# A change to a kernel

A Trainium2 kernel in Tile. Each change is traced through the code before it is run; then its result is given, and at the end why.

## The inputs

From the reference program:

~~~python
D_MODEL = 1024
BATCH = 1
SEQ = 1024
DEPTH = 2
N_MIXERS = 2
D_TOK = 3 * D_MODEL // 4
D_MEM = D_MODEL - D_TOK
HG_EXPAND = 128
HG_HEADS = D_TOK // HG_EXPAND
HG_VDIM = D_TOK // HG_HEADS
HG_CHUNK = 64
GM_CHUNK = 128
GM_GROUPS = 6
GM_GDIM = D_TOK // GM_GROUPS
MEM_LEN = 256
MEM_HEADS = 4
MEM_HDIM = D_MEM // MEM_HEADS
D_FF = -(-8 * D_MODEL // (3 * 256)) * 256
N_A = (DEPTH + 1) // 2
N_B = DEPTH // 2
EPS = 1e-6
kernel_name = "hybrid_hgrn2_gmlp_memxattn"
_first_inputs = setup_inputs
_narrow_inputs = setup_inputs
_drawn_inputs = setup_inputs
def setup_inputs(seed: int = 0) -> dict:
    key = jax.random.key(seed)
    ks = jax.random.split(key, 20)
    f32 = jnp.float32
    def nrm(k, shape, s):
        return jax.random.normal(k, shape, f32) * s
    return {
        "x": nrm(ks[0], (BATCH, SEQ, D_MODEL), 1.0),
        "mem": nrm(ks[1], (BATCH, MEM_LEN, D_MODEL), 1.0),
        "mix_norm": 1.0 + nrm(ks[2], (DEPTH, D_MODEL), 0.02),
        "mem_norm": 1.0 + nrm(ks[3], (DEPTH, D_MODEL), 0.02),
        "w_mem_kv": nrm(ks[4], (DEPTH, D_MODEL, 2 * D_MEM), D_MODEL ** -0.5),
        "w_out": nrm(ks[5], (DEPTH, D_TOK + D_MEM, D_MODEL), (D_TOK + D_MEM) ** -0.5),
        "hg_w_in": nrm(ks[6], (N_A, D_MODEL, 4 * D_TOK + D_MEM), D_MODEL ** -0.5),
        "hg_lb": nrm(ks[7], (DEPTH + 1, D_TOK), 0.5),
        "hg_onorm": 1.0 + nrm(ks[8], (N_A, D_TOK), 0.02),
        "gm_w_in": nrm(ks[9], (N_B, D_MODEL, 2 * D_TOK + D_MEM), D_MODEL ** -0.5),
        "gm_ln_g": 1.0 + nrm(ks[10], (N_B, D_TOK), 0.02),
        "gm_ln_b": nrm(ks[11], (N_B, D_TOK), 0.02),
        "gm_ws": nrm(ks[12], (N_B, GM_GROUPS, GM_CHUNK, GM_CHUNK), GM_CHUNK ** -0.5),
        "gm_bs": 1.0 + nrm(ks[13], (N_B, GM_GROUPS, GM_CHUNK), 0.02),
        "ffn_norm": 1.0 + nrm(ks[14], (DEPTH, D_MODEL), 0.02),
        "w_ffn_in": nrm(ks[15], (DEPTH, D_MODEL, 2 * D_FF), D_MODEL ** -0.5),
        "w_ffn_out": nrm(ks[16], (DEPTH, D_FF, D_MODEL), D_FF ** -0.5),
        "final_norm": 1.0 + nrm(ks[17], (D_MODEL,), 0.02),
    }
def setup_inputs(seed=0):
    import zlib
    import numpy as np
    out = dict(_first_inputs(seed))
    spreads = {}
    factors = {'mem_norm': 8.0,
     'hg_onorm': 5.107,
     'gm_ln_g': 8.0,
     'gm_ln_b': 8.0,
     'gm_bs': 6.528,
     'ffn_norm': 2.962,
     'final_norm': 2.87}
    for name, (base, spread) in spreads.items():
        noise = np.random.default_rng([zlib.crc32(name.encode()), seed]).standard_normal(out[name].shape)
        drawn = base * np.exp(spread * noise) if base else spread * noise
        out[name] = __import__('jax').numpy.asarray(drawn.astype(out[name].dtype))
    for name, factor in factors.items():
        out[name] = (out[name] * factor).astype(out[name].dtype)
    return out
def setup_inputs(seed=0):
    out = dict(_narrow_inputs(seed))
    wider = {'gm_ln_g': 8.31, 'gm_ln_b': 8.3, 'gm_bs': 6.9, 'final_norm': 3.23}
    for name, times in wider.items():
        mean = out[name].mean()
        out[name] = (mean + times * (out[name] - mean)).astype(out[name].dtype)
    return out
def setup_inputs(seed=0):
    import zlib
    import numpy as np
    out = dict(_drawn_inputs(seed))
    spreads = {}
    factors = {}
    for name, (base, spread) in spreads.items():
        noise = np.random.default_rng([zlib.crc32(name.encode()), seed]).standard_normal(out[name].shape)
        drawn = base * np.exp(spread * noise) if base else spread * noise
        out[name] = __import__('jax').numpy.asarray(drawn.astype(out[name].dtype))
    for name, factor in factors.items():
        out[name] = (out[name] * factor).astype(out[name].dtype)
    return out
~~~

## The kernel

This version passes the check below. Parts that the changes do not touch are left out, as marked.

~~~python
from contextlib import ExitStack
import numpy as np
import concourse.bass as bass
import concourse.tile as tile
from concourse import mybir
from concourse._compat import with_exitstack
F32 = mybir.dt.float32
F32R = mybir.dt.float32r
U8 = mybir.dt.uint8
AF = mybir.ActivationFunctionType
ALU = mybir.AluOpType
AX = mybir.AxisListType
P = 128
D = 1024
S = 1024
HALF = 512
KB = D // P
D_TOK = 768
D_MEM = 256
HEADS = 6
M = 256
F_BLOCKS = 22
D_FF = F_BLOCKS * P
EPS = 1e-6
LEVELS = 7
MASKED = 5
MAIN_AHEAD = 2
LN_EXP_SET = 6
MEM_TAGS = [
    [[("f", 2)], [("q", 2)]] * 2,
    [[("k", 1)], [("pr", 4), ("pts", 2)], [("n", 14), ("n", 14)], [("pr", 4), ("pts", 2)]],
]
BESIDE = [
    [("head", 1), ("gate", 0)],
    [("head", 2), ("values", 1)],
    [("head", 3), ("gate", 1)],
    [("head", 4), ("values", 2)],
    [("head", 5), ("gate", 2)],
    [("gate", 3), ("gate", 4), ("gate", 5)],
]
ATT_STEPS = {1: 3, 3: 3, 5: 2, 6: 2, 7: 2}
MIX_STEPS = 15
AHEAD_STEP = 9
C_MIX, C_MEMN, C_FFN, C_FIN, C_ON, C_LNG, C_LNB, C_LB = 0, 16, 32, 48, 56, 62, 68, 74
N_COLS = 92
U_KV = [0, 4]
U_V0 = 8
U_HEAD = 14
U_QM = [32, 40]
U_V1 = 34
U_U = 42
U_WO = [48, 56]
U_FI = [64, 130]
U_FO = [108, 174]
N_UNITS = 196
@with_exitstack
def trunk(ctx: ExitStack, tc: tile.TileContext, xT, memT, wu, cols, wT, bs, ident_in, out):
    nc = tc.nc
    const = ctx.enter_context(tc.tile_pool(name="const", bufs=1))
    xp = ctx.enter_context(tc.tile_pool(name="xp", bufs=16))
    hp = ctx.enter_context(tc.tile_pool(name="hp", bufs=32))
    wp = ctx.enter_context(tc.tile_pool(name="wp", bufs=1))
    nrm = ctx.enter_context(tc.tile_pool(name="nrm", bufs=14))
    ps_mm = ctx.enter_context(tc.tile_pool(name="ps_mm", bufs=4, space=bass.MemoryType.PSUM))
    ps_sm = ctx.enter_context(tc.tile_pool(name="ps_sm", bufs=4, space=bass.MemoryType.PSUM))
    dram = ctx.enter_context(tc.tile_pool(name="dram", bufs=1, space=bass.MemoryType.DRAM))
    def mm_ps():
        return ps_mm.tile([P, HALF], F32, name="mm", tag="mm")
    def sm_ps():
        return ps_sm.tile([P, HALF], F32, name="sm", tag="sm")
    cl = const.tile([P, N_COLS], F32, name="cl")
    nc.sync.dma_start(out=cl, in_=cols)
    ones_d = const.tile([P, P], F32, name="ones_d")
    nc.vector.memset(ones_d, 1.0 / D)
    ones_v = const.tile([P, P], F32, name="ones_v")
    nc.vector.memset(ones_v, 1.0 / P)
    eps = const.tile([P, 1], F32, name="eps")
    nc.vector.memset(eps, EPS)
    gn = const.tile([P, C_LNG], F32, name="gn")
    nc.vector.tensor_scalar(gn, cl[:, :C_LNG], -0.5, None, op0=ALU.mult)
    def gain(c):
        return gn[:, c : c + 1]
    order = []
    order += [U_QM[0], U_QM[0] + 1, U_V0, U_V0 + 1]
    order += [U_KV[0] + i for i in range(4)] + [U_KV[1] + i for i in range(4)]
    order += [U_HEAD, U_HEAD + 1]
    for h in range(HEADS):
        for kind, n in BESIDE[h]:
            order += {
                "head": [U_HEAD + 3 * n, U_HEAD + 3 * n + 1],
                "gate": [U_HEAD + 3 * n + 2],
                "values": [U_V0 + 2 * n, U_V0 + 2 * n + 1],
            }[kind]
    order += [U_WO[0] + i for i in range(8)]
    order += [None]
    order += [U_V1 + i for i in range(6)] + [U_QM[1], U_QM[1] + 1] + [U_U + i for i in range(6)]
    order += [U_WO[1] + i for i in range(8)]
    order += [None]
    ready = {}
    state = {"n": 0, "fetched": 0}
    raws, elsewhere = {}, {}
    def fetch_unit():
        u = order[state["fetched"]]
        state["fetched"] += 1
        raws[u] = raw_tile()
        nc.sync.dma_start(out=raws[u], in_=wu[u])
    def load_unit():
        u = order[state["n"]]
        state["n"] += 1
        if u not in raws:
            fetch_unit()
        raw = raws.pop(u)
        halves = [raw[:, i * HALF : (i + 1) * HALF] for i in range(2)]
        ready[u] = [elsewhere[u](x) if u in elsewhere else wsplit(x) for x in halves]
    def raw_tile():
        return wp.tile([P, 1024], F32, name="raw", tag="raw", bufs=3)
    def wsplit(src):
        hi = wp.tile([P, HALF], F32R, name="wh", tag="wh", bufs=9)
        nc.scalar.copy(hi, src)
        lo = wp.tile([P, HALF], F32R, name="wl", tag="wl", bufs=9)
        nc.vector.tensor_tensor(lo, src, hi.bitcast(F32), op=ALU.subtract)
        return hi, lo
    def wcut(w, at, n=P):
        return cut(w[at // HALF], slice(at % HALF, at % HALF + n))
    def unit(u):
        while u not in ready:
            load_unit()
        at = min(order.index(u) + MAIN_AHEAD, len(order) - 1)
        while state["n"] <= at and order[state["n"]] is not None:
            load_unit()
        return ready[u]
    def split(src, pool=hp, tag="h"):
        bufs = {"bufs": 24} if tag == "e" else {}
        hi = pool.tile([P, HALF], F32R, name="hi", tag=tag, **bufs)
        nc.scalar.copy(hi, src)
        lo = pool.tile([P, HALF], F32R, name="lo", tag=tag, **bufs)
        nc.vector.tensor_tensor(lo, src, hi.bitcast(F32), op=ALU.subtract)
        return hi, lo
    def mm3(ps, a, b, first, last):
        (ah, al), (bh, bl) = a, b
        nc.tensor.matmul(ps, ah, bh, start=first, stop=False)
        nc.tensor.matmul(ps, ah, bl, start=False, stop=False)
        nc.tensor.matmul(ps, al, bh, start=False, stop=last)
    def cut(pair, sl):
        return pair[0][:, sl], pair[1][:, sl]
    def fm_unit(u, acts, kbs=range(KB), bank=mm_ps):
        steps = fm_steps(u, acts, kbs, bank)
        ps = next(steps)
        for _ in steps:
            pass
        return ps
    def fm_steps(u, acts, kbs=range(KB), bank=mm_ps):
        w = unit(u)
        ps = bank()
        kbs = list(kbs)
        for i, kb in enumerate(kbs):
            mm3(ps, wcut(w, kb * P), acts[kb], i == 0, i == len(kbs) - 1)
            yield ps
    def ntile(name):
        return nrm.tile([P, HALF], F32, name=name, tag="n")
    def load_log_tables():
        nc.scalar.add_instruction(
            mybir.InstLoadActFuncSet(name=nc.get_next_instruction_name(), act_func_set_id=LN_EXP_SET, ins=[], outs=[])
        )
    class Sum:
        def __init__(self, adder=None, n=HALF, reload=True, pool=nrm, tag="n", bufs=None):
            self.acc, self.tails, self.adder, self.n, self.reload = None, [], adder or nc.gpsimd, n, reload
            self.count = 0
            self.at = (pool, {"tag": tag} if bufs is None else {"tag": tag, "bufs": bufs})
        def add(self, src, last=False):
            if self.acc is None:
                sq = nrm.tile([P, HALF], F32, name="acc", tag="n")[:, : self.n]
            else:
                sq = self.at[0].tile([P, HALF], F32, name="sq", **self.at[1])[:, : self.n]
            square = nc.scalar.activation(sq, src, AF.Square)
            self.square = square if self.reload else None
            if self.acc is None:
                self.acc = sq
            elif last:
                self.tails.append(sq)
            else:
                self.count += 1
                (nc.vector if self.count > 5 else self.adder).tensor_tensor(self.acc, self.acc, sq, op=ALU.add)
        def rstd(self):
            ps = sm_ps()[:, : self.n]
            parts = [self.acc] + self.tails
            for i, x in enumerate(parts):
                nc.tensor.matmul(ps, ones_d, x, start=i == 0, stop=i == len(parts) - 1)
            return rsqrt(ps, self.square, self.n)
        def rstd_t(self):
            nt = self.n // P
            parts = [self.acc] + self.tails
            ps = sm_ps()[:, :nt]
            for t in range(nt):
                for i, x in enumerate(parts):
                    nc.tensor.matmul(
                        ps[:, t : t + 1], x[:, t * P : (t + 1) * P], ones_d[:, 0:1],
                        start=i == 0, stop=i == len(parts) - 1,
                    )
            return rsqrt(ps, None, nt)
        def piece(self, sl):
            r = Sum(nc.vector, sl.stop - sl.start, self.reload)
            r.acc = self.acc[:, sl]
            return r
    def spread(r, nt):
        rb = nrm.tile([P, HALF], F32, name="rb", tag="n")[:, : nt * P]
        nc.vector.tensor_copy(rb.rearrange("p (t f) -> p t f", f=P), r.unsqueeze(2).broadcast_to([P, nt, P]))
        ps = sm_ps()[:, : nt * P]
        for t in range(nt):
            nc.tensor.transpose(ps[:, t * P : (t + 1) * P], rb[:, t * P : (t + 1) * P], ident)
        return ps
    def rsqrt(ps, after, n=HALF):
        r = nrm.tile([P, HALF], F32, name="r", tag="n")[:, :n]
        a = nrm.tile([P, HALF], F32, name="a", tag="n")[:, :n]
        if after is not None:
            with tc.issue_after(after.ins):
                load_log_tables()
        nc.scalar.activation(r, ps, AF.Ln, bias=eps)
        nc.scalar.activation(r, r, AF.Exp, scale=-0.5)
        nc.vector.tensor_scalar(a, ps, EPS, None, op0=ALU.add)
        nc.vector.tensor_tensor(a, a, r, op=ALU.mult)
        nc.vector.tensor_tensor(a, a, r, op=ALU.mult)
        nc.vector.scalar_tensor_tensor(r, a, -3.0, r, op0=ALU.add, op1=ALU.mult)
        return r
    def normed(xt, r, col, kbs=range(KB)):
        return [pair for _, pair in normed_split([xt[kb] for kb in kbs], r, [col + kb for kb in kbs], lambda: ntile("hf"))]
    def normed_split(xs, r, cols, place, **where):
        res, before = [], None
        for x, c in zip(xs, cols):
            hf = place()
            nc.vector.scalar_tensor_tensor(hf, x, gain(c), r, op0=ALU.mult, op1=ALU.mult)
            if before is not None:
                res.append((before, split(before, **where)))
            before = hf
        return res + [(before, split(before, **where))]
    load_log_tables()
    xin = [[], []]
    def load_x(half, kb):
        t = xp.tile([P, HALF], F32, name="xin", tag="x")
        nc.sync.dma_start(out=t, in_=xT[kb, half])
        xin[half].append(t)
    for kb in range(KB):
        load_x(0, kb)
        if kb in (0, 1):
            raws[order[kb]] = raw_tile()
            state["fetched"] += 1
        if kb in (0, 1, 3, 4):
            part = slice(0, HALF) if kb < 2 else slice(HALF, 2 * HALF)
            u = order[kb % 3 if kb < 4 else 1]
            nc.sync.dma_start(out=raws[u][:, part], in_=wu[u][:, part])
    fetch_unit()
    ident = const.tile([P, P], F32, name="ident")
    for kb in range(KB):
        load_x(1, kb)
        if kb == 1:
            nc.sync.dma_start(out=ident, in_=ident_in)
    acts = [None, None]
    sums = [Sum(nc.vector, reload=False), Sum(nc.vector, reload=False)]
    def gained(half):
        acts[half] = []
        for kb in range(KB):
            x = xin[half][kb]
            hi = hp.tile([P, HALF], F32R, name="hi", tag="h")
            nc.scalar.activation(hi, x, AF.Copy, scale=gain(C_MIX + kb))
            lo = hp.tile([P, HALF], F32R, name="lo", tag="h")
            nc.vector.scalar_tensor_tensor(lo, x, gain(C_MIX + kb), hi.bitcast(F32), op0=ALU.mult, op1=ALU.subtract)
            acts[half].append((hi, lo))
            sums[half].add(x)
    def norms_in(half):
        rt = const.tile([P, 4], F32, name=f"rt{half}")
        nc.vector.tensor_copy(rt, sums[half].rstd_t())
        r = ntile("r")
        nc.scalar.copy(r, spread(rt, 4))
        return r, rt
    gained(0)
    def together(*chains):
        chains = list(chains)
        while chains:
            chains = [c for c in chains if next(c, chains) is not chains]
    kTs = [None, None]
    def attention(layer, pool, qm, b, half, into):
        both = [[], []]
        q, k = split(qm, nrm, "n"), kTs[layer]
        yield
        for tp in range(2):
            pss = [sm_ps() for _ in range(2)]
            for i in range(2):
                t = 2 * tp + i
                for n, (qx, kx) in enumerate(((0, 0), (0, 1), (1, 0))):
                    for j in range(2):
                        hd = slice(j * 64, j * 64 + 64)
                        nc.tensor.matmul(
                            pss[j][:, i * M : (i + 1) * M], q[qx][hd, t * P : (t + 1) * P],
                            k[kx][hd, b * M : (b + 1) * M], start=n == 0, stop=n == 2,
                        )
            yield
            for j, ps in enumerate(pss):
                st = pool.tile([P, 8], F32, name="st", tag="st", bufs=4)
                nc.vector.tensor_reduce(st[:, 0:2], ps.rearrange("p (i m) -> p i m", i=2), axis=AX.X, op=ALU.max)
                nc.vector.tensor_scalar(st[:, 2:4], st[:, 0:2], -0.125, None, op0=ALU.mult)
                pr = pool.tile([P, 2, M], F32, name="pr", tag="pr", bufs=4)
                for i in range(2):
                    nc.scalar.activation(
                        pr[:, i, :], ps[:, i * M : (i + 1) * M], AF.Exp, bias=st[:, 2 + i : 3 + i], scale=0.125,
                        accum_out=st[:, 4 + i : 5 + i],
                    )
                nc.vector.reciprocal(st[:, 6:8], st[:, 4:6])
                for i in range(2):
                    nc.vector.tensor_scalar(pr[:, i, :], pr[:, i, :], st[:, 6 + i : 7 + i], None, op0=ALU.mult)
                both[j].append(pr)
                yield
        turned = []
        for mb in range(2):
            for j in range(2):
                pt = sm_ps()
                for t in range(4):
                    nc.tensor.transpose(
                        pt[:, t * P : (t + 1) * P], both[j][t // 2][:, t % 2, mb * P : (mb + 1) * P], ident
                    )
                pts = ntile("pts") if mb else pool.tile([P, HALF], F32, name="pts", tag="pts", bufs=2)
                nc.scalar.copy(pts, pt)
                turned.append(pts)
                yield
        po = sm_ps()
        for mb in range(2):
            for j in range(2):
                nc.tensor.matmul(
                    po[j * 64 : j * 64 + 64, :], vm[layer][:, mb, b * P + j * 64 : b * P + j * 64 + 64], turned[2 * mb + j],
                    start=(mb == 0), stop=(mb == 1),
                )
        yield
        o = xp.tile([P, HALF], F32, name="mo", tag="x")
        nc.scalar.copy(o, po)
        into[half][6 + b] = o
    def out_proj(layer, ex, heads, x_old, k_order):
        hs = [[None] * KB, [None] * KB]
        for half in range(2):
# ... lines 338 to 341 left out
        LAG, EARLY = 5, 3
# ... lines 343 to 350 left out
        EARLY_AT = a_last - 2
        for n, (d, half) in enumerate(seq):
            t = xp.tile([P, HALF], F32, name="xn", tag="x")
# ... lines 354 to 367 left out
        first = normed_split(
            xn[0], ra, [C_FFN + layer * KB + kb for kb in range(KB)],
            lambda: ex.tile([P, HALF], F32, name="hfa", tag="e", bufs=24),
        )
        return xn, first, sums[1], quads
    class Quad:
        def __init__(self, layer, n, early=None):
# ... lines 375 to 379 left out
            if early is not None:
                r2 = [early.tile([P, HALF], F32, name="r2", tag="e", bufs=24) for _ in range(2)]
# ... lines 382 to 388 left out
        def second(self):
            r2 = raw_tile()
            nc.sync.dma_start(out=r2, in_=wu[self.u2])
            self.a["21"], self.a["22"] = r2[:, :HALF], r2[:, HALF:]
        def early_sums(self):
            a = self.a
            self.weights("4")
            nc.vector.tensor_tensor(a["22"], a["21"], a["22"], op=ALU.add)
            nc.vector.tensor_tensor(a["21"], a["11"], a["21"], op=ALU.subtract)
            nc.vector.tensor_tensor(a["11"], a["22"], a["11"], op=ALU.subtract)
            nc.vector.tensor_tensor(a["12"], a["12"], a["11"], op=ALU.subtract)
            a["5"], a["7"], a["6"], a["3"] = a["22"], a["21"], a["11"], a["12"]
        def sums(self):
            a = self.a
            a["7"] = ntile("s3")
            nc.vector.tensor_tensor(a["7"], a["11"], a["21"], op=ALU.subtract)
            nc.vector.tensor_tensor(a["21"], a["21"], a["22"], op=ALU.add)
            nc.vector.tensor_tensor(a["11"], a["21"], a["11"], op=ALU.subtract)
            nc.vector.tensor_tensor(a["12"], a["12"], a["11"], op=ALU.subtract)
            a["5"], a["6"], a["3"] = a["21"], a["11"], a["12"]
        def weights(self, names):
            for name in names:
                src = self.a[{"1": "11", "2": "12", "4": "22"}.get(name, name)]
                self.w[name] = split(src, self.early, "e") if name in self.apart else wsplit(src)
        def product(self, name, ps, acts, start=False):
            for i in range(4):
                (ah, al), (bh, bl) = cut(self.w[name], slice(i * P, (i + 1) * P)), acts[i]
                for k, (a, b) in enumerate(((ah, bh), (ah, bl), (al, bh))):
                    nc.tensor.matmul(
                        ps, a, b, start=start and i == 0 and k == 0, stop=i == 3 and k == 2, skip_group_check=True
                    )
        def head(self, acts):
            self.head1(acts)
            self.head2(acts)
        def head1(self, acts):
            self.b = mm_ps()
            self.product("1", self.b, acts["1"], True)
            self.c11 = ntile("c11")
            nc.scalar.copy(self.c11, self.b)
        def head2(self, acts, bank=mm_ps):
            a = bank()
            self.product("2", a, acts["2"], True)
            nc.vector.tensor_tensor(self.c11, a, self.c11, op=ALU.add)
        def step(self, name, acts, early=False):
            if name == "3":
                if early:
# ... lines 435 to 463 left out
    def ffn_in(layer, ex, xn, first, rest, quads, hd):
        col = C_FFN + layer * KB
        t = {"1": [first[i][1] for i in range(4)], "2": [first[4 + i][1] for i in range(4)]}
        def normed_b(kb):
            hf = ntile("hfb")
            nc.vector.scalar_tensor_tensor(hf, xn[1][kb], gain(col + kb), r, op0=ALU.mult, op1=ALU.mult)
            return hf
        def ready_b(name):
# ... lines 472 to 488 left out
            else:
# ... lines 490 to 494 left out
                t["4"] = [split(x, ex, "e") for x in t["4"]]
        def finish(n, q, gate):
            f = n // 2 * 2
            if gate is None:
                q.c21 = ntile("c21")
                for src, dst in ((q.b, q.c21), (q.c11, q.c11), (q.u, q.u), (q.p, q.p)):
                    nc.scalar.activation(dst, src, AF.Silu)
                return
            places = ((q.b, gate.c21, f + 1, 0), (q.c11, gate.c11, f, 0), (q.u, gate.u, f, 1), (q.p, gate.p, f + 1, 1))
            for src, g, block, half in places:
                nc.vector.tensor_tensor(g, src, g, op=ALU.mult)
                nc.sync.dma_start(out=hd[block, half], in_=g)
# ... lines 507 to 514 left out
        for _ in range(2):
# ... lines 516 to 532 left out
        gate = early[2]
# ... lines 534 to 544 left out
    def ffn_out(layer, ex, xn, hd, done):
        FH = F_BLOCKS // 2
        LOADS, OPS, CUT = 6, 2, 4
# ... lines 548 to 550 left out
        raw, w, h = {}, {}, {}
        sub = lambda o, a, b: nc.vector.tensor_tensor(o, a, b, op=ALU.subtract)
        def hidden(f, half, pool):
            x = pool.tile([P, HALF], F32, name="hid", **({"tag": "h"} if pool is hp else {"tag": "e", "bufs": 24}))
            nc.sync.dma_start(out=x, in_=hd[f, half])
            return x
        def rows(units, cols):
            x = raw_tile().rearrange("p (u c) -> p u c", c=HALF)
            for i, u in enumerate(units):
                nc.sync.dma_start(out=x[:, i], in_=wu[u0 + u][:, cols])
            return [x[:, i] for i in range(len(units))]
        def in_pairs(p, f, cols):
            if f % 2 == 0:
                fs = range(f, min(f + 2, FH))
                for i, r in zip(fs, rows([FH + i for i in fs], cols)):
                    raw[p, i] = r
        def load(p, f):
            if p == "1":
                s[f] = hp.tile([P, HALF], F32, name="s", tag="h")
# ... lines 570 to 611 left out
        block = {"1": (0, 1), "5": (1, 0), "6": (0, 0), "3": (0, 0), "7": (1, 0), "2": (0, 1), "4": (1, 1)}
        def product(p, f, d, start, sl=slice(0, HALF)):
            (ah, al), (bh, bl) = cut(w[p, f], slice(d * P, (d + 1) * P)), cut(h[p, f], sl)
            for k, (a, b) in enumerate(((ah, bh), (ah, bl), (al, bh))):
                nc.tensor.matmul(
                    banks[d][:, sl], a, b, start=start and f == 0 and k == 0, stop=f == FH - 1 and k == 2,
                    skip_group_check=True,
                )
        def add(p, d, total, sl=slice(0, HALF), last=False):
            db, half = block[p]
            x = xn[half][4 * db + d][:, sl]
            nc.vector.tensor_tensor(x, banks[d][:, sl], x, op=ALU.add)
            if total is not None:
                total.add(x, last)
# ... lines 626 to 629 left out
        for n, (p, f) in enumerate(steps):
# ... lines 631 to 645 left out
            if layer == 1 and p == "4" and f >= CUT:
                if f == FH - 1:
                    for _ in chain:
                        pass
                    for sl in (slice(0, 256), slice(256, HALF)):
# ... lines 651 to 655 left out
                        for _ in done(1, spread(total.rstd_t(), 2) if sl.start else total.rstd(), sl):
                            pass
                continue
            for d in range(4):
                product(p, f, d, start)
            if f == FH - 1:
                for d in range(4):
                    add(p, d, sums[block[p][1]] if p in "3724" else None)
                if p == "2":
                    chain = done(0, sums[0].rstd(), slice(0, HALF))
            if p == "4" and f > 1:
                next(chain, None)
        def second_half():
            for _ in done(1, sums[1].rstd(), slice(0, HALF)):
                pass
        return second_half
    lb = const.tile([P, HEADS], F32, name="lb")
    oml = const.tile([P, HEADS], F32, name="oml")
    lt = const.tile([P, 24], F32, name="lt")
    l3 = cl[:, C_LB : C_LB + 18].rearrange("p (r h) -> p r h", r=3)
    nc.vector.tensor_tensor(lt[:, :6], l3[:, 0], l3[:, 1], op=ALU.max)
    nc.vector.tensor_tensor(lt[:, :6], lt[:, :6], l3[:, 2], op=ALU.max)
    le = lt[:, 6:24].rearrange("p (r h) -> p r h", r=3)
    for i in range(3):
        nc.vector.tensor_tensor(le[:, i], l3[:, i], lt[:, :6], op=ALU.subtract)
    nc.scalar.activation(lt[:, 6:24], lt[:, 6:24], AF.Exp)
    nc.vector.tensor_tensor(lt[:, :6], le[:, 0], le[:, 1], op=ALU.add)
# ... lines 683 to 687 left out
    with tc.tile_pool(name="m0", bufs=1) as mp:
        vt = {}
        def v_steps(pair, halves=(0, 1)):
            ws = [unit(U_V0 + 2 * pair), unit(U_V0 + 2 * pair + 1)]
            for half in halves:
                tiles = [xp.tile([P, HALF], F32, name="v", tag="x") for _ in range(2)]
                for t in range(4):
                    ps = mm_ps()
                    for kb in range(KB):
                        mm3(
                            ps[:, :256], cut(acts[half][kb], slice(t * P, (t + 1) * P)),
                            wcut(ws[kb // 4], (kb % 4) * 256, 256), kb == 0, kb == KB - 1,
                        )
                        if kb < KB - 1:
                            yield 1
                    for j in range(2):
                        nc.scalar.activation(
                            tiles[j][:, t * P : (t + 1) * P], ps[:, j * P : (j + 1) * P], AF.Copy,
                            scale=scales[half][1][:, t : t + 1],
                        )
                    yield 1
                for j in range(2):
                    vt[2 * pair + j, half] = tiles[j]
        def v_pair(pair, halves):
            for _ in v_steps(pair, halves):
                pass
        def memory(layer):
            mh = []
            for i in range(4):
                pair = []
                where = MEM_TAGS[layer][i]
                for tag, bufs in where:
                    n = 2 * HALF // len(where)
                    t = (nrm if tag == "n" else mp).tile([P, n], F32R, name="mh", tag=tag, bufs=bufs)
                    pair += [t[:, j : j + HALF] for j in range(0, n, HALF)]
                for j in range(2):
                    sl, g = slice(j * M, (j + 1) * M), gain(C_MEMN + layer * KB + 2 * i + j)
                    nc.scalar.activation(pair[0][:, sl], mt[i][:, sl], AF.Copy, scale=g)
                    nc.vector.scalar_tensor_tensor(
                        pair[1][:, sl], mt[i][:, sl], g, pair[0][:, sl].bitcast(F32), op0=ALU.mult, op1=ALU.subtract
                    )
                mh.append(pair)
            return mh
        qm = {}
        scales = [None, None]
        for half in range(2):
            pss = [fm_unit(U_QM[0] + b, acts[half], bank=sm_ps) for b in range(2)]
            if half == 0:
                scales[0] = norms_in(0)
            r = scales[half][0]
            for b in range(2):
                t = xp.tile([P, HALF], F32, name="qm", tag="x")
                nc.vector.tensor_tensor(t, pss[b], r, op=ALU.mult)
                qm[b, half] = t
            if half == 0:
                gained(1)
                scales[1] = norms_in(1)
                mt = []
                msum = Sum(nc.vector, reload=False, pool=mp, tag="pr", bufs=4)
                for i in range(4):
                    t = xp.tile([P, HALF], F32, name="memt", tag="x")
                    nc.sync.dma_start(out=t, in_=memT[i])
                    mt.append(t)
                    msum.add(t)
            v_pair(0, [half])
        mhs = [memory(0), None]
        mps = sm_ps()[:, :2]
        for t in range(2):
            for u in range(2):
                nc.tensor.matmul(
                    mps[:, t : t + 1], msum.acc[:, u * M + t * P : u * M + (t + 1) * P], ones_d[:, 0:1],
                    start=u == 0, stop=u == 1,
                )
        mrt = const.tile([P, 2], F32, name="mrt")
        nc.vector.tensor_copy(mrt, rsqrt(mps, None, 2))
        mr = ntile("mr")[:, :M]
        nc.scalar.copy(mr, spread(mrt, 2))
        kT, vm = [], []
        kvs = dram.tile([2, P, 2, M], F32, name="kvs")
        for layer in range(2):
            mh = mhs[layer]
            if layer == 0:
                mhs[1] = memory(1)
            def macts(kb, c0, n):
                return cut(mh[kb // 2], slice((kb % 2) * M + c0, (kb % 2) * M + c0 + n))
            kt, v = (mp.tile([P, 2, M], F32, name=n, **({} if layer == 0 else {"tag": "pr", "bufs": 4})) for n in ("kt", "vm"))
            for b in range(2):
                w = unit(U_KV[layer] + b)
                ps = mm_ps()
                for kb in range(KB):
                    mm3(ps[:, :M], wcut(w, kb * P), macts(kb, 0, M), kb == 0, kb == KB - 1)
                nc.vector.tensor_tensor(kt[:, b, :], ps[:, :M], mr, op=ALU.mult)
            ws = [unit(U_KV[layer] + 2), unit(U_KV[layer] + 3)]
            for b in range(2):
                ps = mm_ps()
                for kb in range(KB):
                    mm3(
                        ps[:, :M], macts(kb, b * P, P), wcut(ws[kb // 4], (kb % 4) * M, M),
                        kb == 0, kb == KB - 1,
                    )
                nc.vector.tensor_scalar(v[:, b, :], ps[:, :M], mrt[:, b : b + 1], None, op0=ALU.mult)
            kT.append(kt)
            vm.append(v)
            if layer == 1:
                nc.sync.dma_start(out=kvs[0], in_=kt)
                nc.sync.dma_start(out=kvs[1], in_=v)
        mk = mp.tile([P, MASKED, 8, 32], U8, name="mk")
        for l in range(MASKED):
# ... lines 796 to 804 left out
            for u in range(2):
                rows = slice(64 * u, 64 * u + 64)
                nc.gpsimd.tensor_copy(
                    mk[rows, l], t[rows, 32 * u : 32 * u + 32].unsqueeze(1).broadcast_to([64, 8, 32])
                )
        id64 = mp.tile([P, 64], F32, name="id64")
        nc.vector.tensor_tensor(id64, ident[:, :64], ident[:, 64:], op=ALU.add)
        sc = mp.tile([P, 8, P], F32, name="sc")
# ... lines 813 to 815 left out
        def head_steps(h):
            f = mp.tile([P, S], F32, name="f", tag="f", bufs=2)
            q = mp.tile([P, S], F32, name="q", tag="q", bufs=2)
# ... lines 819 to 835 left out
        def gate_steps(h):
            for half in range(2):
                for i, ps in enumerate(fm_steps(U_HEAD + 3 * h + 2, acts[half])):
                    if i < KB - 1:
                        yield 2
                g = ntile("g")
                nc.vector.tensor_tensor(g, ps, scales[half][0], op=ALU.mult)
                nc.scalar.activation(g, g, AF.Silu)
                gates[h, half] = g
                gated(h, half)
                yield 2
        def gated(h, half):
            if (h, half) in gates and heads[half][h] is not None:
                o = heads[half][h]
                nc.vector.tensor_tensor(o, o, gates.pop((h, half)), op=ALU.mult)
        NC = S // P
        def head_mix(h):
            f, q = pre[h]
            k = mp.tile([P, S], F32, name="k", tag="k", bufs=1)
            nc.vector.tensor_scalar(k, f, -1.0, 1.0, op0=ALU.mult, op1=ALU.add)
            scd = mp.tile([P, NC, 64], F32, name="scd", tag="scd", bufs=1)
            def halves(ps, m, w):
                view = ps[:, : NC * w].rearrange("p (c t) -> p c t", c=NC)
                for c in range(NC):
                    for at in (0, 64):
                        yield view[at : at + m, c, :], k[:, c * P + at : c * P + at + m], slice(c * P + at, c * P + at + 64)
# ... lines 862 to 871 left out
            def scaled(l, tot):
                n = 1 << l
                nb = S // (2 * n)
                pair = tot[:, : 2 * nb].rearrange("p (b u) -> p b u", u=2)
                for dst, u in ((k, 0), (qd, 1)):
                    view = dst.rearrange("p (b u n) -> p b u n", u=2, n=n)[:, :, u, :]
                    nc.vector.tensor_tensor(
                        view, view, pair[:, :, 1 - u : 2 - u].broadcast_to([P, nb, n]), op=ALU.mult
                    )
            tot = f
            for l in range(LEVELS):
# ... lines 883 to 919 left out
                if l in (0, LEVELS - 1):
                    new = mp.tile([P, nb], F32, name=f"tot{l}", tag=f"tot{l}", bufs=1 if l == 0 else 2)
# ... lines 922 to 936 left out
            def updates(half):
# ... lines 938 to 943 left out
                for c in range(4):
                    cs, n = slice(c * P, (c + 1) * P), 4 * half + c
                    before.append(s)
                    new = mp.tile([P, P], F32, name="s", tag="s", bufs=5)
# ... lines 948 to 952 left out
            def outputs(half):
                v, po = vt[h, half], sm_ps()
                for c in range(4):
                    cs, n = slice(c * P, (c + 1) * P), 4 * half + c
                    if before[n] is not None:
                        nc.tensor.matmul(po[:, cs], before[n], qd[:, n * P : (n + 1) * P], start=True, stop=False)
                    nc.tensor.matmul(po[:, cs], v[:, cs], sc[:, n], start=before[n] is None, stop=True)
                sq = nrm.tile([P, HALF], F32, name="sq", tag="n")
                pos[half] = po, sq, nc.scalar.activation(sq, po, AF.Square)
            def normed_out(half):
                po, sq, square = pos[half]
                pm = sm_ps()
                nc.tensor.matmul(pm, ones_v, sq, start=True, stop=True)
                r = rsqrt(pm, square)
                o = vt[h, half]
                nc.vector.scalar_tensor_tensor(o, po, gain(C_ON + h), r, op0=ALU.mult, op1=ALU.mult)
                heads[half][h] = o
                gated(h, half)
# ... lines 971 to 980 left out
        def all_beside(h):
            for kind, n in BESIDE[h]:
                yield from {"head": head_steps, "gate": gate_steps, "values": v_steps}[kind](n)
        for _ in head_steps(0):
            pass
        costs = {"head": 2 * 4 * KB, "gate": 2 * 2 * KB, "values": 8 * KB}
        with tc.manual_schedule(engines={mybir.EngineType.PE}):
# ... lines 988 to 1008 left out
    xs = dram.tile([KB, 2, P, HALF], F32, name="xs")
    hd = [dram.tile([F_BLOCKS, 2, P, HALF], F32, name=f"hd{i}") for i in range(2)]
    with tc.tile_pool(name="e0", bufs=1) as ex:
# ... lines 1012 to 1014 left out
        def to_layer1(half, r, sl):
            for d in range(KB):
                nc.sync.dma_start(out=xs[d, half], in_=xn[half][d])
            nxt[half] = []
            for kb in range(KB):
                nxt[half] += normed(xn[half], r, C_MIX + KB, [kb])
                yield
        second_half = ffn_out(0, ex, xn, hd[0], to_layer1)
    acts = nxt
    heads = [[None] * KB, [None] * KB]
    with tc.tile_pool(name="m1", bufs=1) as mp:
        for k, part in enumerate((kT, vm)):
            part[1] = mp.tile([P, 2, M], F32, name=f"kv{k}")
            nc.sync.dma_start(out=part[1], in_=kvs[k])
        kTs[1] = split(kT[1].rearrange("p b m -> p (b m)"), nrm, "n")
        vz = [[mp.tile([P, D_TOK], F32, name="vz", tag="vz", bufs=8) for _ in range(4)] for _ in range(2)]
        bn = nrm.tile([P, HALF], F32, name="bn", tag="n")[:, :144].rearrange("p (t c s) -> p t c s", c=3, s=6)
        def v_part(ps, half, t, kb, w, at, n):
            mm3(ps[:, :n], cut(acts[half][kb], slice(t * P, (t + 1) * P)), wcut(w, at, n), kb == 0, kb == KB - 1)
        def v_out(ps, half, t, c, n):
            dst = vz[half][t][:, c * 256 : c * 256 + n]
            nc.scalar.activation(dst, ps[:, :n], AF.Gelu)
            for i in range(n // 256):
                nc.vector.bn_stats(bn[:, half * 4 + t, c + i, :], dst[:, i * 256 : (i + 1) * 256])
# ... lines 1039 to 1055 left out
        for half in range(2):
# ... lines 1057 to 1061 left out
        wt = mp.tile([P, HEADS, P], F32, name="wt")
        nc.sync.dma_start(out=wt, in_=wT)
        tri = nrm.tile([P, HALF], F32, name="tri", tag="n")[:, :P]
# ... lines 1065 to 1069 left out
        bg = mp.tile([P, HEADS, P], F32, name="bg")
        nc.sync.dma_start(out=bg.rearrange("p g t -> p (g t)"), in_=bs.partition_broadcast(P))
        lb128 = mp.tile([P, HEADS], F32, name="lb128")
# ... lines 1073 to 1082 left out
        for b in range(2):
            for half in range(2):
                ps = fm_unit(U_QM[1] + b, acts[half])
                t = xp.tile([P, HALF], F32, name="qm", tag="x")
                nc.scalar.copy(t, ps)
                qm[b, half] = t
        mv = mp.tile([P, 8, 2], F32, name="mv")
        for t in range(8):
            nc.vector.bn_aggr(mv[:, t, :], bn[:, t].rearrange("p c s -> p (c s)"))
        va = mp.tile([P, 8], F32, name="va")
        vr = mp.tile([P, 8], F32, name="vr")
        nc.vector.tensor_scalar(va, mv[:, :, 1], EPS, None, op0=ALU.add)
        nc.scalar.activation(vr, va, AF.Ln)
        nc.scalar.activation(vr, vr, AF.Exp, scale=-0.5)
# ... lines 1097 to 1101 left out
        for half in range(2):
# ... lines 1103 to 1107 left out
            for g in range(HEADS):
# ... lines 1109 to 1114 left out
                o = xp.tile([P, HALF], F32, name="sv", tag="x")
                nc.vector.scalar_tensor_tensor(
                    o.rearrange("p (n t) -> p n t", n=4), ps.rearrange("p (n t) -> p n t", n=4),
                    cl[:, C_LNG + g : C_LNG + g + 1], bg[:, g, :].unsqueeze(1).broadcast_to([P, 4, P]),
                    op0=ALU.mult, op1=ALU.add,
                )
                sv[half][g] = o
        def u_unit(g, half):
            ps = fm_unit(U_U + g, acts[half])
            u = nrm.tile([P, HALF], F32, name="sq", tag="n")
            nc.scalar.activation(u, ps, AF.Gelu)
            nc.vector.tensor_tensor(sv[half][g], sv[half][g], u, op=ALU.mult)
            heads[half][g] = sv[half][g]
        atts = [attention(1, mp, qm[g // 2, g % 2], g // 2, g % 2, heads) for g in range(4)]
        units = [(g, half) for g in range(HEADS) for half in range(2)]
        next(atts[0])
        with tc.manual_schedule(engines={mybir.EngineType.PE}):
            for g in range(4):
                for _ in range(6):
                    next(atts[g])
                if g < 3:
                    next(atts[g + 1])
                u_unit(*units[3 * g])
                u_unit(*units[3 * g + 1])
                for _ in range(4):
                    next(atts[g])
                u_unit(*units[3 * g + 2])
                for _ in atts[g]:
                    pass
    with tc.tile_pool(name="e1", bufs=1) as ex:
        xn, first, rest, quads = out_proj(1, ex, heads, xs, [6, 7, 0, 1, 2, 3, 4, 5])
        ffn_in(1, ex, xn, first, rest, quads, hd[1])
        def final(half, r, sl):
            for d in range(KB):
                o = xn[half][d][:, sl]
                if half == 0:
                    nc.scalar.activation(o, o, AF.Copy, scale=gain(C_FIN + d))
                    nc.gpsimd.tensor_tensor(o, o, r, op=ALU.mult)
                else:
                    nc.vector.scalar_tensor_tensor(o, o, gain(C_FIN + d), r, op0=ALU.mult, op1=ALU.mult)
                (nc.scalar if half and sl.start and d % 2 else nc.sync).dma_start(out=out[d, half, :, sl], in_=o)
                yield
        ffn_out(1, ex, xn, hd[1], final)
def _cols_unit(w, c0):
    return w[:, c0 : c0 + P].reshape(KB, P, P).transpose(1, 0, 2).reshape(P, 1024)
def _moving_units(w, c0):
    a = w[:, c0 : c0 + 256].reshape(2, 4, P, 256).transpose(0, 2, 1, 3)
    return [a[0].reshape(P, 1024), a[1].reshape(P, 1024)]
def _wide_units(w, c0):
    a = w[:, c0 : c0 + HALF].reshape(4, 2, P, HALF).transpose(0, 2, 1, 3)
    return [x.reshape(P, 1024) for x in a]
def _pack(v):
    f = {k: np.asarray(a) for k, a in v.items()}
    units = []
    for i in range(2):
        w = f["w_mem_kv"][i]
        units += [_cols_unit(w, 0), _cols_unit(w, P)] + _moving_units(w, D_MEM)
    w = f["hg_w_in"][0]
    for p in range(3):
        units += _moving_units(w, 2 * D_TOK + 256 * p)
    for h in range(HEADS):
        for part in (1, 0, 3):
            units.append(_cols_unit(w, part * D_TOK + h * P))
    units += [_cols_unit(w, 4 * D_TOK), _cols_unit(w, 4 * D_TOK + P)]
    w = f["gm_w_in"][0]
    units += _wide_units(w, D_TOK) + _moving_units(w, D_TOK + HALF)
    units += [_cols_unit(w, 2 * D_TOK), _cols_unit(w, 2 * D_TOK + P)]
    units += [_cols_unit(w, g * P) for g in range(HEADS)]
    for i in range(2):
        units += [_cols_unit(f["w_out"][i], d * P) for d in range(KB)]
    for i in range(2):
        w = f["w_ffn_in"][i]
        for j in range(F_BLOCKS):
            units += [_cols_unit(w, j * P), _cols_unit(w, D_FF + j * P)]
        units += [f["w_ffn_out"][i][j * P : (j + 1) * P] for j in range(F_BLOCKS)]
    assert len(units) == N_UNITS
    def col(a):
        return a.reshape(-1, P).T
    cols = np.concatenate(
        [col(f[n]) for n in ("mix_norm", "mem_norm", "ffn_norm", "final_norm", "hg_onorm", "gm_ln_g", "gm_ln_b", "hg_lb")],
        axis=1,
    )
    return {
        "xT": f["x"][0].T.reshape(KB, P, 2, HALF).transpose(0, 2, 1, 3),
        "memT": f["mem"][0].T.reshape(4, 2, P, M).transpose(0, 2, 1, 3).reshape(4, P, HALF),
        "wu": np.stack(units),
        "cols": cols,
        "wT": f["gm_ws"][0].transpose(2, 0, 1),
        "bs": f["gm_bs"].reshape(-1),
        "ident": np.eye(P, dtype=np.float32),
    }
def kernel(**inputs):
    import concourse.bacc as _bacc
    from concourse.bass_utils import run_bass_kernel_spmd as _run
    nc = _bacc.Bacc("TRN2", target_bir_lowering=False, num_devices=1, dynamic_dma_scratch_size=1024)
    arrays, args = {}, []
    for name, a in _pack(inputs).items():
        a = np.ascontiguousarray(a)
        arrays[f"in_{name}_dram"] = a
        args.append(nc.dram_tensor(f"in_{name}_dram", a.shape, mybir.dt.from_np(a.dtype), kind="ExternalInput").ap())
    args.append(nc.dram_tensor("out_0_dram", (KB, 2, P, HALF), F32, kind="ExternalOutput").ap())
    with tile.TileContext(nc) as tc:
        trunk(tc, *args)
    r = _run(nc, [arrays], core_ids=[0])
# ... lines 1219 to 1221 left out
~~~

## The check

Each version is built for the chip and then run in the instruction-level simulator with its race detector on. The run must end, and the outputs must be finite and agree with the reference within bounds. A version can fail by a data race, a semaphore race, a deadlock, NaN or inf, wrong values, a read of memory that it has not written, or a refusal by the build. The simulator fills memory that was never written with NaN and refuses most reads of bytes that still belong to an earlier tile. Tile gives a tile its slot at its first write; tiles of one tag take their slots in the order in which the code first writes them, while other ready work may be reordered; a deadlock over slots is found when the kernel is built.

## Change 1, to the kernel above

~~~diff
--- before.py
+++ after.py
@@ -32,15 +32,16 @@
 ]
 BESIDE = [
     [("head", 1), ("gate", 0)],
-    [("head", 2), ("values", 1)],
-    [("head", 3), ("gate", 1)],
+    [("head", 2), ("gate", 1)],
+    [("head", 3), ("gate", 2)],
     [("head", 4), ("values", 2)],
-    [("head", 5), ("gate", 2)],
-    [("gate", 3), ("gate", 4), ("gate", 5)],
+    [("head", 5), ("gate", 3)],
+    [("gate", 4), ("gate", 5)],
 ]
 ATT_STEPS = {1: 3, 3: 3, 5: 2, 6: 2, 7: 2}
 MIX_STEPS = 15
 AHEAD_STEP = 9
+WARM = 14
 C_MIX, C_MEMN, C_FFN, C_FIN, C_ON, C_LNG, C_LNB, C_LB = 0, 16, 32, 48, 56, 62, 68, 74
 N_COLS = 92
 U_KV = [0, 4]
@@ -69,7 +70,7 @@
     def sm_ps():
         return ps_sm.tile([P, HALF], F32, name="sm", tag="sm")
     cl = const.tile([P, N_COLS], F32, name="cl")
-    nc.sync.dma_start(out=cl, in_=cols)
+    nc.scalar.dma_start(out=cl, in_=cols)
     ones_d = const.tile([P, P], F32, name="ones_d")
     nc.vector.memset(ones_d, 1.0 / D)
     ones_v = const.tile([P, P], F32, name="ones_v")
@@ -81,7 +82,7 @@
     def gain(c):
         return gn[:, c : c + 1]
     order = []
-    order += [U_QM[0], U_QM[0] + 1, U_V0, U_V0 + 1]
+    order += [U_QM[0], U_QM[0] + 1] + [U_V0 + i for i in range(4)]
     order += [U_KV[0] + i for i in range(4)] + [U_KV[1] + i for i in range(4)]
     order += [U_HEAD, U_HEAD + 1]
     for h in range(HEADS):
@@ -239,15 +240,17 @@
         t = xp.tile([P, HALF], F32, name="xin", tag="x")
         nc.sync.dma_start(out=t, in_=xT[kb, half])
         xin[half].append(t)
+    def half_unit(i, j):
+        u = order[i]
+        if u not in raws:
+            raws[u] = raw_tile()
+            state["fetched"] += 1
+        part = slice(j * HALF, (j + 1) * HALF)
+        nc.sync.dma_start(out=raws[u][:, part], in_=wu[u][:, part])
     for kb in range(KB):
         load_x(0, kb)
-        if kb in (0, 1):
-            raws[order[kb]] = raw_tile()
-            state["fetched"] += 1
-        if kb in (0, 1, 3, 4):
-            part = slice(0, HALF) if kb < 2 else slice(HALF, 2 * HALF)
-            u = order[kb % 3 if kb < 4 else 1]
-            nc.sync.dma_start(out=raws[u][:, part], in_=wu[u][:, part])
+        if kb in (0, 2, 3, 4):
+            half_unit(*((0, 0), None, (1, 0), (0, 1), (1, 1))[kb])
     fetch_unit()
     ident = const.tile([P, P], F32, name="ident")
     for kb in range(KB):
@@ -256,22 +259,26 @@
             nc.sync.dma_start(out=ident, in_=ident_in)
     acts = [None, None]
     sums = [Sum(nc.vector, reload=False), Sum(nc.vector, reload=False)]
-    def gained(half):
-        acts[half] = []
-        for kb in range(KB):
+    def gained(half, kbs=range(KB)):
+        acts[half] = acts[half] or []
+        for kb in kbs:
             x = xin[half][kb]
             hi = hp.tile([P, HALF], F32R, name="hi", tag="h")
             nc.scalar.activation(hi, x, AF.Copy, scale=gain(C_MIX + kb))
             lo = hp.tile([P, HALF], F32R, name="lo", tag="h")
             nc.vector.scalar_tensor_tensor(lo, x, gain(C_MIX + kb), hi.bitcast(F32), op0=ALU.mult, op1=ALU.subtract)
             acts[half].append((hi, lo))
+    def squared(half):
+        for x in xin[half]:
             sums[half].add(x)
-    def norms_in(half):
+    def roots_in(half):
         rt = const.tile([P, 4], F32, name=f"rt{half}")
         nc.vector.tensor_copy(rt, sums[half].rstd_t())
+        return rt
+    def spread_in(rt):
         r = ntile("r")
         nc.scalar.copy(r, spread(rt, 4))
-        return r, rt
+        return r
     gained(0)
     def together(*chains):
         chains = list(chains)
@@ -708,9 +715,6 @@
                     yield 1
                 for j in range(2):
                     vt[2 * pair + j, half] = tiles[j]
-        def v_pair(pair, halves):
-            for _ in v_steps(pair, halves):
-                pass
         def memory(layer):
             mh = []
             for i in range(4):
@@ -730,26 +734,76 @@
             return mh
         qm = {}
         scales = [None, None]
-        for half in range(2):
-            pss = [fm_unit(U_QM[0] + b, acts[half], bank=sm_ps) for b in range(2)]
-            if half == 0:
-                scales[0] = norms_in(0)
-            r = scales[half][0]
+        def v_products(pss, half, i):
+            w = unit(U_V0 + i)
+            for t in range(4):
+                for kb in (2 * i, 2 * i + 1):
+                    mm3(
+                        pss[t], cut(acts[half][kb], slice(t * P, (t + 1) * P)), wcut(w, (kb % 2) * HALF, HALF),
+                        kb == 0, kb == KB - 1,
+                    )
+        def v_out(pss, half):
+            tiles = [xp.tile([P, HALF], F32, name="v", tag="x") for _ in range(4)]
+            for t in range(4):
+                for j in range(4):
+                    nc.scalar.activation(
+                        tiles[j][:, t * P : (t + 1) * P], pss[t][:, j * P : (j + 1) * P], AF.Copy,
+                        scale=scales[half][1][:, t : t + 1],
+                    )
+            for j in range(4):
+                vt[j, half] = tiles[j]
+        def queries(half, b, kbs, pss):
+            w = unit(U_QM[0] + b)
+            for kb in kbs:
+                mm3(pss[b], wcut(w, kb * P), acts[half][kb], kb == 0, kb == KB - 1)
+        def queries_out(half, pss):
             for b in range(2):
                 t = xp.tile([P, HALF], F32, name="qm", tag="x")
-                nc.vector.tensor_tensor(t, pss[b], r, op=ALU.mult)
+                nc.vector.tensor_tensor(t, pss[b], scales[half][0], op=ALU.mult)
                 qm[b, half] = t
-            if half == 0:
-                gained(1)
-                scales[1] = norms_in(1)
-                mt = []
-                msum = Sum(nc.vector, reload=False, pool=mp, tag="pr", bufs=4)
-                for i in range(4):
-                    t = xp.tile([P, HALF], F32, name="memt", tag="x")
-                    nc.sync.dma_start(out=t, in_=memT[i])
-                    mt.append(t)
-                    msum.add(t)
-            v_pair(0, [half])
+        with tc.manual_schedule(engines={mybir.EngineType.PE}):
+            idle = mm_ps()
+            for _ in range(WARM):
+                nc.tensor.matmul(idle[:, :P], ones_d, ones_d, start=True, stop=True)
+            pss = [sm_ps(), sm_ps()]
+            for b in range(2):
+                queries(0, b, range(4), pss)
+            for kb in range(4, KB):
+                for b in range(2):
+                    queries(0, b, [kb], pss)
+            squared(0)
+            vps = [mm_ps() for _ in range(4)]
+            for i in range(2):
+                v_products(vps, 0, i)
+            gained(1, range(5))
+            rt = roots_in(0)
+            for i in range(2, 3):
+                v_products(vps, 0, i)
+            scales[0] = spread_in(rt), rt
+            v_products(vps, 0, 3)
+            queries_out(0, pss)
+            gained(1, range(5, KB))
+            v_out(vps, 0)
+            pss = [sm_ps() for _ in range(2)]
+            for kb in range(KB):
+                for b in range(2):
+                    queries(1, b, [kb], pss)
+            squared(1)
+            mt = []
+            msum = Sum(nc.vector, reload=False, pool=mp, tag="pr", bufs=4)
+            for i in range(4):
+                t = xp.tile([P, HALF], F32, name="memt", tag="x")
+                nc.sync.dma_start(out=t, in_=memT[i])
+                mt.append(t)
+                msum.add(t)
+            vps = [mm_ps() for _ in range(4)]
+            rt = roots_in(1)
+            v_products(vps, 1, 0)
+            scales[1] = spread_in(rt), rt
+            queries_out(1, pss)
+            for i in range(1, 4):
+                v_products(vps, 1, i)
+            v_out(vps, 1)
         mhs = [memory(0), None]
         mps = sm_ps()[:, :2]
         for t in range(2):
@@ -1170,8 +1224,7 @@
         w = f["w_mem_kv"][i]
         units += [_cols_unit(w, 0), _cols_unit(w, P)] + _moving_units(w, D_MEM)
     w = f["hg_w_in"][0]
-    for p in range(3):
-        units += _moving_units(w, 2 * D_TOK + 256 * p)
+    units += _wide_units(w, 2 * D_TOK) + _moving_units(w, 2 * D_TOK + HALF)
     for h in range(HEADS):
         for part in (1, 0, 3):
             units.append(_cols_unit(w, part * D_TOK + h * P))
~~~

### Trace

1. The diff in order.
 - `BESIDE`: `("values", 1)` goes, and the gates move one head earlier.
 - `WARM = 14`: a new constant.
 - `cl` is loaded by `nc.scalar.dma_start`.
 - `order`: four V units, `U_V0`..`U_V0+3`, now follow the two query units.
 - `half_unit`: the first raw halves are fetched after x blocks 0, 2, 3 and 4 (tag `raw`, 3 slots).
 - `gained` loses its squares, which move to `squared`; `norms_in` becomes `roots_in` and `spread_in`.
 - `v_pair` goes. `v_products`, `v_out`, `queries`, `queries_out` and a straight-line body under `manual_schedule` for PE replace the `for half` loop (tags `mm`, `sm`, `wh`, `wl`, `x`, `h`, `n`).
 - `_pack`: V columns 0..511 become four wide units, and the last 256 columns stay as two moving units.

2. `BESIDE` and `order`. Gates by head are 0; 1; 2; none; 3; 4 and 5, so each gate 0..5 occurs once. Heads 1..5 each occur once. Values 2 at h=3 appends `U_V0 + 4`, `U_V0 + 5`. With units 0..3 at the front, every V unit is in `order` once, so `order.index` finds each of them.

3. `cl`: a plain fp32 DMA from the ACT queue. The Trainium skill lists ACT as an HWDGE issuer for plain copies, and Tile orders the readers by the tile's dependencies. Its readers (`gn` and `l3` among them) use the same tile. This closes.

4. `half_unit`. kb=0 gives (0,0): raw for unit `order[0]`, columns 0..511. kb=2 gives (1,0), kb=3 gives (0,1), kb=4 gives (1,1). The tuple has five entries and index 1 is never used. `fetched` becomes 2, and `fetch_unit()` then fetches `order[2]` = `U_V0`. Three raw slots hold three tiles, and both halves of each are written before `wsplit` reads them.

5. Packing against reading. `_wide_units(w, c0)` reshapes (4, 2, P, 512), so unit i holds kb = 2i in columns 0..511 and kb = 2i+1 in 512..1023. `v_products(pss, half, i)` reads `wcut(w, (kb % 2) * HALF, HALF)`: `w[0]` for even kb, `w[1]` for odd, slice 0..512 of each. Heads are 128 columns each, and `v_out` cuts j*128 for j=0..3 into `vt[j, half]`. The last pair uses `_moving_units` at offset 512, matching `v_steps(2)`. The unit count per V remains 4+2 = 6. Values would be right.

6. PSUM. `idle` takes one `mm` slot and its 14 matmuls write columns 0..127, with `ones_d` set by memset. Then `vps` wants four `mm` tiles; the fourth waits only for the idle matmuls, which are earlier on PE. Each `pss[t]` is a bank of its own: start at kb=0, stop at kb=7, nothing else opened in it. `sm`: two query banks, one for `rstd_t`, one for `spread`, four in all. No bank is over-subscribed in half 0. In half 1 the new `pss` takes two `sm` slots once `roots_in`'s and `spread`'s tiles or the old pair are drained by VectorE and ScalarE, whose inputs precede on PE.

7. Activations. `h` has 32 slots; half 0 takes 16 and half 1 takes 16. `gained(1, range(5))` then `range(5, KB)` append kb 0..7 in order, with `acts[half] or []` keeping the first five. The squares' `n` tiles are transient. `xin` tiles are released after `gained` and `squared`, and `qm`/`v` tiles take those `x` slots: 16 xin, of which half 0's eight free before the 2+4 tiles of half 0 are needed. This closes.

8. Weights. `wsplit` is unchanged: `tag="wh", bufs=9` and `tag="wl", bufs=9`. Each unit calls it twice, so a unit costs two `wh` and two `wl` slots. How long does each unit live? `ready[u]` is filled once, and `unit` reloads nothing (`while u not in ready`). So half 1's `queries(1, b, ...)` and `v_products(vps, 1, i)` read the very tiles written for half 0. QM0, QM1, V0, V1, V2, V3 are therefore all live from first use in half 0 until their last read in half 1: 6 × 2 = 12 tiles against 9 slots.

9. Is that demand real, or does something free a slot in time? First writes by tag, in code order: QM0a, QM0b, QM1a, QM1b, V0a, V0b, V1a, V1b, V2a fill slots 1 to 9. V2b is the tenth. A slot returns only after all accessors of its tile:
 - QM0a and QM0b: last read by `queries(1, 0, [kb])`, kb 0..3 and 4..7;
 - QM1a and QM1b: likewise with b=1;
 - V0, V1, V2a: last read in `v_products(vps, 1, i)`.
All of these stand in the half 1 part.

10. Where does V2b stand on PE? `v_products(vps, 0, i)` with i=2 runs `unit(U_V0 + 2)`, t=0, kb=4 from V2a, then kb=5 from V2b: `wcut(w, (5 % 2) * HALF, HALF)` is `w[1]`. That matmul comes before `queries(1, ...)` in the text, and the body is inside `with tc.manual_schedule(engines={mybir.EngineType.PE})`, so PE keeps the written order. PE at V2b needs the ScalarE copy into V2b, which needs a `wh` slot; the earliest freed slot needs `queries(1, 0, [0..3])`, later on PE. The circle is closed.

11. Could `elsewhere` break the circle by placing some units outside `wh`? It is printed as `raws, elsewhere = {}, {}`, and no printed line before this block adds to it. Lines 683 to 687 are left out, in the middle of the `lb`/`oml` sums and before `mp` exists. In the old code the front four units cost 8 tiles, so nothing there needed an override. The diff adds no entry.

12. Did the old loop avoid it? It kept QM0, QM1, V0, V1: eight of nine slots. The ninth and tenth tiles belonged to KV0 from the lookahead, read only after both halves, so a wait there was harmless. Here the tenth tile is needed within half 0. The `wl` tag repeats the same circle.

13. Weighing. The packing, banks, activations and DMAs close. The slot circle over `wh`/`wl` holds on every schedule that respects the PE order, and it appears when slots are allotted at the build, before any value could be wrong. The only reservation is an unseen entry in `elsewhere`. The forecast is a deadlock over the nine weight slots, met at V2's second half.

Verdict before the run: it deadlocks (chance of passing: 6 in 100).

### Result

The version deadlocked.

~~~text
DeadlockException: Deadlock detected!
Tile wh_314 (needed by I-315, InstTensorCopy from kernel.py::120) is waiting for a slot of tag 'wh' (without tag= or offset=, a tile's tag is its name) of pool 'wp' (bufs=9); all of that tag's slots are held by wh_199, wh_203, wh_207, wh_211, wh_215, wh_219, wh_237, wh_241, wh_310.
Tile raw_454 (needed by I-455, InstDMACopy from kernel.py::107) is waiting for a slot of tag 'raw' (without tag= or offset=, a tile's tag is its name) of pool 'wp' (bufs=3); all of that tag's slots are held by raw_308, raw_342, raw_411.
If the tiles on a line above must be live at the same time, raise bufs= for their tag or give some of them another tag.
  line 1269, in kernel: with tile.TileContext(nc) as tc:
~~~

## Trying a fix

Steps 8 to 10 found this. In the message `wh_314` is `U_V0 + 2`'s second half, the tenth tile, while `wh_199` to `wh_310` hold all nine slots. A repair must place at least three pairs elsewhere; `elsewhere` and the idle tags `f` and `q` supply four.

~~~diff
--- before.py
+++ after.py
@@ -735,4 +735,13 @@
         qm = {}
         scales = [None, None]
+        def query_split(tag):
+            def place(src):
+                t = mp.tile([P, S], F32R, name="wq", tag=tag, bufs=2)
+                hi, lo = t[:, :HALF], t[:, HALF:]
+                nc.scalar.copy(hi, src)
+                nc.vector.tensor_tensor(lo, src, hi.bitcast(F32), op=ALU.subtract)
+                return hi, lo
+            return place
+        elsewhere[U_QM[0]], elsewhere[U_QM[0] + 1] = query_split("f"), query_split("q")
         def v_products(pss, half, i):
             w = unit(U_V0 + i)
~~~

The query pairs fill two `f` and two `q` slots, so the four V units take eight of nine `wh` and `wl` slots. The ninth goes to the lookahead, whose next half may wait until half 1 because nothing there reads it. `memory(0)` takes `f` and `q` afterwards, waiting only on `queries(1, ...)`, which do not need it. Tag sizes and counts stay, so space does not grow. The left-out head code under the new `BESIDE` order remains the main risk. Chance of passing: 80 in 100.

The patched version passed the check.

The run confirms the cause as far as the build and simulator go; the patched version was not run on a chip. The patch cures the fault and keeps the change's order of work. It gives up the early start of `memory(0)`, whose `f` and `q` tiles now wait for half 1's query products. "waiting only on" is too narrow: it also reads `mt[i]`. "A repair must place at least three pairs elsewhere" is too strict: three more `wh` and `wl` slots, if they fit, would also hold the twelve tiles, at more space.

## Why change 1 failed

Tile returns a slot only after its tile's last accessor, and tiles of one tag get slots in written order; both rules are Tile's. Under a fixed PE order, a tile that finds every slot held, and that PE needs before any release, can therefore never arrive. Before the change, two V units stood in front instead of four, so every tile read by both halves had a slot, and only tiles of the memory units, read later, had to wait.

On a chip. The build stops while the instructions are being ordered, so no program exists and nothing reaches a chip.

The trace in hindsight. Steps 8 to 10 decided it, and the message bears their count out.

Step 1 is false in "the gates move one head earlier": gate 1 moves from list entry 2 to 1, gate 2 from 4 to 2 and gate 3 from 5 to 4, while gates 0, 4 and 5 stay. It did not affect the finding.

Step 11 left open an unseen `elsewhere` entry, resting partly on left-out lines. The wait on `wh` settles that none saved these units, and the patched version passes by adding such entries for the two query units. Step 12's `wl` circle is not named by the message.

To carry over. When a change keeps more tiles of one tag live at once, as cached weight units that a second pass reads again, count the live tiles in written order against the tag's slots. Then check whether the first tile that does not fit is needed, through an engine's fixed order or a data dependency, before any slot can be released.
